# A change to a kernel

A Trainium2 kernel in raw Bass. Each change is traced through the code before it is run; then its result is given, and at the end why.

## The inputs

From the reference program:

~~~python
D_MODEL = 1024
BATCH = 1
SEQ = 256
DEPTH = 1
GRID_W = 64
CTX_LEN = 256
EPS = 1e-6
DN_HEADS = 4
DN_DK = 128
DN_DV = 128
DN_KEY = DN_HEADS * DN_DK
DN_VAL = DN_HEADS * DN_DV
DN_CONV = 3
CHUNK = 64
SC_WIDTH = 512
SC_CONV = 3
FN_GROUPS = 4
FN_GROUP_DIM = 128
FN_WIDTH = FN_GROUPS * FN_GROUP_DIM
N_BRANCH = 3
D_FF = ((8 * D_MODEL // 3 + 255) // 256) * 256
IN_SIZES = (2 * DN_KEY + DN_VAL, DN_VAL, 4 * DN_HEADS, 3 * SC_WIDTH, FN_WIDTH)
N_IN = 2 * DN_KEY + DN_VAL + DN_VAL + 4 * DN_HEADS + 3 * SC_WIDTH + FN_WIDTH
DEPTH_2 = 2
HEAD_DIM = 64
ROPE_BASE = 10000.0
CHUNK_2 = 128
D_RET = D_MODEL // 2
D_MLSTM = D_MODEL // 2
H_RET = D_RET // HEAD_DIM
H_MLSTM = D_MLSTM // HEAD_DIM
CONV_W = 3
AB_IN = 4 * D_RET + 4 * D_MLSTM + 4 * H_MLSTM
AB_SPLITS = tuple(int(s) for s in np.cumsum([D_RET] * 4 + [D_MLSTM] * 4))
H_ATTN = D_MODEL // HEAD_DIM
H_KV = 4
GQA_G = H_ATTN // H_KV
WINDOW = 128
BLK = 128
ATTN_IN = D_MODEL + 2 * H_KV * HEAD_DIM
def setup_inputs(seed=0):
    out = dict(first_inputs(seed))
    for name, value in second_inputs(seed + 1).items():
        if name != "x":
            out[name + "_2"] = value
    return out
def setup_inputs(seed=0):
    import zlib
    import numpy as np
    out = dict(_drawn_inputs(seed))
    spreads = {}
    factors = {'ctx': 12.032,
     'c_ctx': 20.693,
     'norm1_g': 6.198,
     'dn_a_log': 2.978,
     'dn_onorm_g': 35.307,
     'b_gate': 8.0,
     'norm2_g': 8.0,
     'final_g': 2.683,
     'norm_w_2': 5.555,
     'ret_norm_w_2': 8.0,
     'mlstm_conv_b_2': 64.0,
     'mlstm_norm_w_2': 46.26,
     'attn_q_norm_w_2': 21.458,
     'attn_k_norm_w_2': 8.0,
     'attn_sink_2': 8.0}
    for name, (base, spread) in spreads.items():
        noise = np.random.default_rng([zlib.crc32(name.encode()), seed]).standard_normal(out[name].shape)
        drawn = base * np.exp(spread * noise) if base else spread * noise
        out[name] = jnp.asarray(drawn.astype(out[name].dtype))
    for name, factor in factors.items():
        out[name] = (out[name] * factor).astype(out[name].dtype)
    return out
~~~

## The kernel

This version passes the check below. Parts that the changes do not touch are left out, as marked.

~~~python
import numpy as np
import concourse.bass as bass
import concourse.mybir as mybir
F32 = mybir.dt.float32
F32R = mybir.dt.float32r
ALU = mybir.AluOpType
ACT = mybir.ActivationFunctionType
AX = mybir.AxisListType
P = 128
D = 1024
KD = D // P
L = 256
T = 2 * L
# ... lines 14 to 43 left out
CALL, NCALL = _columns((("ident", P), ("mean_d", P), ("ones", P), ("mean_128", P), ("mean_64", P), ("big_f", P),
                        ("big_b", P)))
C1, NC1 = _columns((("lev_f", (LV - 1) * 64), ("lev_b", (LV - 1) * 64), ("id64", 64), ("dft_ch", 2 * P), ("dft_tok", 4 * L)))
C2, NC2 = _columns((("rope_c", L), ("rope_s", L), ("swap", P), ("dist_f", P), ("dist_b", P),
# ... lines 48 to 53 stand in the diff
    def add(*key):
        tile[key] = len(tile)
# ... lines 56 to 58 left out
        for key in keys:
# ... lines 60 to 65 left out
        for key in keys:
# ... lines 67 to 72 left out
        for key in keys:
# ... lines 74 to 78 left out
        for key in keys:
            entry(KD * P, [key])
    def use(keys):
        for key in keys:
# ... lines 83 to 86 left out
        for key in keys:
# ... lines 88 to 94 left out
    def mod(count=1):
        for _ in range(count):
            n = mods[0]
            if n < MODS:
                chunk("mod", n)
                direct([("modrow", n)])
            if 0 < n <= MODS:
                add("modcol", n - 1)
            mods[0] += 1
# ... lines 104 to 134 left out
    for j in range(6, 16):
        what, i = (("z", 0), ("scc", 0), ("sx", 0), ("sb", 0), ("fn", 0))[(j - 6) // 2][0], 2 * (j % 2)
# ... lines 137 to 145 stand in the diff
        add("ktok", c)
        add("vtok", c)
    for b, (gate, y) in enumerate((("g1", "ysc"), ("g2", "yfn"))):
# ... lines 149 to 189 left out
    entry(KD * P, [("g0", 5)])
# ... lines 191 to 196 stand in the diff
    mod(2)
# ... lines 198 to 235 left out
    for j in range(4):
        what, i = ("mq", "mk")[j // 2], 2 * (j % 2)
        if j:
# ... lines 239 to 247 stand in the diff
        split("w_ab", 10 + j, [("mo", 2 * j), ("mo", 2 * j + 1)])
# ... lines 249 to 267 left out
    for n in (6, 7):
# ... lines 269 to 279 stand in the diff
        split("w_abo", j, [("abo", 2 * j), ("abo", 2 * j + 1)])
# ... lines 281 to 283 left out
    load("w_at", 4, [("ak", 0), ("ak", 1)])
# ... lines 285 to 287 left out
    use([("ak", 0), ("ak", 1)])
    by_token("w_atv", 0, [("av", 0, c) for c in range(NC)])
    for i in range(2):
        add("akss", i)
    for i in range(2):
# ... lines 293 to 298 stand in the diff
                use([("aq", i)])
# ... lines 300 to 324 left out
def build(nc, dram, out):
# ... lines 326 to 329 left out
    def sb(name, shape, at=None, dt=F32):
        n = int(np.prod(shape[1:]))
        start = words[0] if at is None else at
        assert start + n <= limit, (name, start + n, limit)
        if at is None:
            words[0] += n
        return nc.alloc_sbuf_tensor_at(name, list(shape), dt, offset=base + 4 * start)
# ... lines 337 to 363 left out
    arena = words[0]
    def S(name):
        a, b = SMALL[name]
        return small[:, a:b]
    def CA(name):
        a, b = CALL[name]
        return call[:, a:b]
# ... lines 371 to 373 left out
    ident = CA("ident")
# ... lines 375 to 377 left out
    qk = sb("qk", [P, 8, T], arena)
# ... lines 379 to 391 left out
# ... lines 392 to 398 stand in the diff
    B["aT"] = sb("d_aT", [P, 2, 4, CH], spare)
    B["wT"] = B["A"]
# ... lines 401 to 405 left out
    B["qg"] = B["E"]
# ... lines 407 to 423 left out
    gb = sb("gb", [P, 4, T], arena + 14336)
    rout = sb("rout", [P, 4, T], arena + 16384)
    mout = sb("mout", [P, 4, T], arena + 18432)
# ... lines 427 to 441 left out
# ... lines 442 to 447 stand in the diff
# ... lines 448 to 456 left out
    msq = sb("msq", [P, 2, T], spare)
# ... lines 458 to 460 left out
    ak = sb("ak", [P, 2, T], arena + 2048)
# ... lines 462 to 467 left out
    asq = sb("asq", [P, 2, T], arena + 19456)
    ars = sb("ars", [P, 2, T], arena + 20480)
# ... lines 470 to 485 left out
    def sem(name):
        if name not in named:
            named[name] = nc.alloc_semaphore(name)
        return named[name]
    def full(eng, *key):
        eng.wait_ge(psum_full, tile[key] + 1)
    def evacuated(eng, *key):
        eng.wait_ge(bank_free[tile[key] % BANKS], tile[key] // BANKS + 1)
    def bank(*key):
        return ps[:, tile[key] % BANKS, :]
    def free(ins, *key):
        ins.then_inc(bank_free[tile[key] % BANKS], 1)
# ... lines 498 to 515 left out
        def link(ins):
            own[who] += 1
            ins.then_inc(s, 1)
            eng.wait_ge(s, own[who])
# ... lines 520 to 522 left out
    def vbf(i):
        return B["vb"][:, i].rearrange("p a b -> p (a b)")
    def softplus_act(act, link, name, r, midway=None):
# ... lines 526 to 533 left out
        V = nc.vector
# ... lines 535 to 544 left out
    def scan_dve(dve, src, dst, op, start, done):
        V = nc.vector
        for d in range(2):
            rr = slice(32 * d, 32 * d + 32)
# ... lines 549 to 551 left out
                ins = V.tensor_tensor_scan(dst[rr, tk][:, ::turn], CA("ones")[rr, :], src[rr, tk][:, ::turn], start,
                                           ALU.mult, op)
        ins.then_inc(sem(done), 1)
        dve.wait_ge(sem(done), 1)
    HALF = (slice(0, 64), slice(64, P))
# ... lines 557 to 570 left out
    def _(sp):
# ... lines 572 to 575 left out
        for n, ch in enumerate(chunks):
# ... lines 577 to 582 left out
            src = dram[ch["name"]][ch["i"]]
            sp.dma_start(raw[n % RAW][:, 0:src.shape[1]], src).then_inc(landed[n % RAW], 16)
# ... lines 585 to 598 left out
        link = linker(pool, "pool", pool_own)
# ... lines 600 to 607 left out
        for key in (("g1", 7), ("g2", 7)):
# ... lines 609 to 641 left out
    def _(pe):
# ... lines 643 to 645 left out
        def begin(*key):
            t = tile[key]
            assert t == nexts[0], (key, t, nexts[0])
            nexts[0] += 1
            if t >= BANKS:
                pe.wait_ge(bank_free[t % BANKS], t // BANKS)
            return ps[:, t % BANKS, :]
        def close(ins):
            ins.then_inc(psum_full, 1)
# ... lines 655 to 662 left out
        def dense(key, xh, xl, nk, cols, before=None):
# ... lines 664 to 696 left out
        def hdense(key, cols, first=None):
# ... lines 698 to 701 left out
        def mod_one():
# ... lines 703 to 706 left out
            if n < MODS:
                w = slot("mod", n)
                b = begin("modrow", n)
                for k in range(KD):
                    j = k % 4
                    o = SMALL["cvec"][0] + 16 * min(n // 24, 1) + 2 * k
                    ins = nc.tensor.matmul(b[32 * j:32 * j + 32, 0:256], small[:, o:o + 32],
                                           w[:, 256 * k:256 * k + 256], start=(k < 4), stop=(k >= 4),
                                           skip_group_check=True)
# ... lines 716 to 723 left out
        def mod(count=1):
            for _ in range(count):
                mod_one()
        def square_sum(name, k, src=sqh):
# ... lines 728 to 741 left out
        def spread(name):
# ... lines 743 to 745 left out
            for g in groups_of(name):
# ... lines 747 to 752 stand in the diff
            if m == KD - 1:
                square_sum(name, m - 1, src)
                square_sum(name, m, src)
# ... lines 756 to 809 left out
        for what in ("z", "scc", "sx", "sb", "fn"):
            for i in range(4):
                hdense((what, i), LAT)
# ... lines 813 to 819 stand in the diff
        b = begin("gt", 0)
        for c in range(NC):
            ins = nc.tensor.transpose(b[:, P * c:P * c + P], RM[:, P * c:P * c + P], ident)
        close(ins)
        for g in range(4):
# ... lines 825 to 827 left out
            for t in range(2):
# ... lines 829 to 834 stand in the diff
            for t in range(2):
# ... lines 836 to 838 left out
                                           start=(t + cs == 0), stop=(t + cs == 2))
# ... lines 840 to 846 stand in the diff
                for hd in range(4):
                    ins = nc.tensor.transpose(b[:, P * hd:P * hd + P], src[:, hd, P * c:P * c + P], ident)
                close(ins)
        for br, (gate, y, src) in enumerate((("g1", "ysc", scy), ("g2", "yfn", fy))):
# ... lines 851 to 858 left out
        for s in range(NC):
# ... lines 860 to 934 left out
                    ins = nc.tensor.matmul(b[near, 64 * i:64 * i + 64], B["A"][far, d, i, near],
                                           B["TT"][far, d, i, far], start=True, stop=True)
# ... lines 937 to 982 left out
            if s < 3:
                for n in two:
                    evacuated(pe, "V", n)
                    b = begin("U", n)
                    for i in hh:
                        ins = nc.tensor.matmul(b[:, P * i:P * i + P], B["kd"][:, n % 2, i, :], B["Y"][:, n % 2, i, :],
                                               start=True, stop=True)
                    close(ins)
# ... lines 991 to 1000 stand in the diff
# ... lines 1001 to 1005 left out
        for m in range(KD):
            dense(("wo", m), lambda k: mgh[:, k, :], lambda k: mgl[:, k, :], KD, slice(0, L),
# ... lines 1008 to 1016 left out
        for what, src, x in (("rswq", "rq", lq), ("rswk", "rk", lk)):
# ... lines 1018 to 1044 left out
        for s in range(NC):
# ... lines 1046 to 1068 left out
            if s < 3:
                pe.wait_ge(sem("r_kd"), 2 * s + 2)
                b = begin("RU", s)
                for d, c in enumerate((cf, cbk)):
                    for t in range(4):
                        for e, h in enumerate(HALF):
# ... lines 1075 to 1078 left out
        for j in range(4):
# ... lines 1080 to 1089 stand in the diff
            hdense(("mo", i), ALL)
# ... lines 1091 to 1094 left out
        for c in range(NC):
            ins = nc.tensor.transpose(b[:, P * c:P * c + P], scr[:, 5, CH * c:CH * c + CH], ident)
# ... lines 1097 to 1108 left out
        for s in range(NC):
# ... lines 1110 to 1148 left out
            for j in range(8):
                for d in range(2):
                    nc.tensor.matmul(b[32 * d:32 * d + 32, 0:P], K2("hot")[:, 7 - j:39 - j],
                                     PTm[d][:, 4 * (j % 2) + j // 2, :], start=(j == 0), stop=False,
                                     skip_group_check=True)
            for t in range(4):
                for d in range(2):
                    ins = nc.tensor.matmul(b[32 * d:32 * d + 32, 0:P], NS[:, d, t, :], qa[:, d, t, :], start=False,
                                           stop=(t == 3), skip_group_check=True)
            close(ins)
            if s < 3:
                for d, c in enumerate(cc):
                    n = 2 * s + d
                    b = begin("MU", n)
                    for t in range(4):
                        for e, h in enumerate(HALF):
                            ins = nc.tensor.matmul(b[h, 65 * t:65 * t + 65], kw[:, d, t, h], v_head(c, t, e, 65),
# ... lines 1166 to 1175 stand in the diff
                  (lambda k: pe.wait_ge(sem("rm_split"), k + 1)) if m == 0 else None)
# ... lines 1177 to 1181 left out
        hdense_pair([("ak", 0), ("ak", 1)], "c1")
# ... lines 1183 to 1189 stand in the diff
        def query_sums(i):
            pe.wait_ge(sem("q_sq"), i + 1)
            b = begin("aqss", i)
            for qt in range(2):
                ins = nc.tensor.matmul(b[:, 2 * qt:2 * qt + 2], asq[:, i % 2, P * qt:P * qt + P],
                                       CA("mean_64")[:, 0:P:64], start=True, stop=True)
            close(ins)
            evacuated(pe, "aq", i)
# ... lines 1198 to 1203 stand in the diff
        for i in (6, 7):
            query_sums(i)
        for u in range(-1, 16 + 2):
# ... lines 1207 to 1213 stand in the diff
                    close(nc.tensor.matmul(b[hf], aq[h, i, P * qt:P * qt + P], ak[h, i // 4, :],
# ... lines 1215 to 1243 left out
    def _(act):
        link = linker(act, "act", act_own)
        A = nc.scalar.activation
        eps = S("eps")
# ... lines 1248 to 1256 left out
        def mod(count=1):
            for _ in range(count):
                n = modn[0]
                modn[0] += 1
                if n < MODS:
                    full(act, "modrow", n)
                    free(A(modrow[:, n % 2, :], bank("modrow", n)[:, 0:256], ACT.Copy), "modrow", n)
# ... lines 1264 to 1280 left out
        def shift(name, nidx, nm_res):
            lay, sec = nidx // 2, 3 * (nidx % 2)
            for k in range(KD):
                act.wait_ge(sem(name + "_mul"), k + 1)
                for r, cc in nm_res:
                    v = 0 if r is res_l else 1
                    ins = A(h_hi[:, k, cc], hraw[:, k % 4, cc], ACT.Identity,
                            bias=mods[:, lay, 8 * sec + k, v:v + 1])
# ... lines 1289 to 1299 left out
        def final_squares(k):
            A(sqh[:, k, L:T], res_l[:, k, :], ACT.Square)
            A(sqh[:, k, 0:L], res_l[:, k, :], ACT.Square, scale=S("fing")[:, k:k + 1]).then_inc(sem("b1_sq"), 1)
# ... lines 1303 to 1338 left out
        A(S("cvec"), S("cvec"), ACT.Silu).then_inc(sem("cst_ready"), 1)
# ... lines 1340 to 1367 left out
        A(rows[0:64, 0, :], bank("ba", 0)[0:64, :], ACT.Identity, bias=S("dtb")[0:64, :]).then_inc(sem("dsp_x"), 1)
# ... lines 1369 to 1373 left out
        for what in ("z", "scc", "sx", "sb", "fn"):
            for i in range(4):
                if i % 2 and what != "z":
# ... lines 1377 to 1381 left out
                    A(sqr[:, m % 2, :], qk[:, m, :], ACT.Square).then_inc(sem("l2_sq"), 1)
# ... lines 1383 to 1389 left out
                elif what == "fn":
                    full(act, "fn", i)
                    evacuated(act, "sx", i)
# ... lines 1393 to 1402 stand in the diff
# ... lines 1403 to 1415 left out
        for c in range(NC):
# ... lines 1417 to 1425 stand in the diff
                ahead(gate, m)
                full(act, gate, m)
                free(A(dst[:, m, :], bank(gate, m)[:, 0:L], ACT.Sigmoid, bias=S("bgate")[:, off + m:off + m + 1]),
                     gate, m)
        def open_gate(m):
            full(act, "g0", m)
            free(A(ogate[:, m, :], bank("g0", m)[:, 0:L], ACT.Sigmoid, bias=S("bgate")[:, m:m + 1]), "g0", m)
        for s in range(NC):
            cs = chunk_of(s)
            lat = s >= 2
            for d in range(2):
# ... lines 1437 to 1448 left out
                A(B["E"][:, d], B["E"][:, d], ACT.Exp, scale=-1.0).then_inc(sem("D"), 1)
            mod(4)
            for lv in range(1, LV):
# ... lines 1452 to 1459 left out
                if lat and lv == 1:
                    for d in range(2):
                        n = 2 * s + d
                        act.wait_ge(sem("E2"), n - 3)
                        A(B["E"][:, d], B["E"][:, d], ACT.Exp, scale=-1.0).then_inc(sem("DT"), 1)
                if lat and lv == 2:
                    for d in range(2):
                        n = 2 * s + d
                        evacuated(act, "KQ", n)
                        A(B["E"][:, d], GRb[:, d], ACT.Exp).then_inc(sem("eGR"), 1)
# ... lines 1470 to 1477 left out
            for d in range(2):
                n = 2 * s + d
                full(act, "V", n)
                free(A(B["Y"][:, d], bank("V", n).rearrange("p (h e) -> p h e", h=4), ACT.Copy), "V", n)
        for i in range(2):
            if i == 0:
                evacuated(act, "O", 7)
            A(B["vb"][:, i].rearrange("p (h a) b -> p h (a b)", h=2), oacc[:, 2 * i:2 * i + 2, :],
# ... lines 1486 to 1492 stand in the diff
# ... lines 1493 to 1507 left out
        A(rc[:, 64:P], bank("ss", "b1")[:, 64:P], ACT.Sqrt, bias=eps).then_inc(sem("fin_eps"), 1)
# ... lines 1509 to 1536 left out
        for i in range(4):
            ahead("rg", i)
            full(act, "rg", i)
# ... lines 1540 to 1554 stand in the diff
                act.wait_ge(sem("mconv_sum"), m - 2)
# ... lines 1556 to 1559 left out
        def conv_silu(m):
            dst = lq[:, m, :] if m < 4 else lk[:, m - 4, :]
            act.wait_ge(sem("mconv_sum"), m + 1)
            A(dst.rearrange("p (r w) -> p r w", r=2),
              cy2[:, m % 2, 0:2 * (L + 1)].rearrange("p (r w) -> p r w", r=2)[:, :, 0:L], ACT.Silu,
              bias=S("mcb")[:, m:m + 1]).then_inc(sem("mconv_done"), 1)
        for m in range(9):
# ... lines 1567 to 1577 stand in the diff
                conv_silu(m - 1)
# ... lines 1579 to 1582 left out
        A(scr[0:64, 4, :], bank("mg", 0)[0:64, :], ACT.Identity, bias=S("gateb")[0:64, :])
        free(A(scr[0:64, 1, :], bank("mg", 0)[64:P, :], ACT.Copy), "mg", 0)
        evacuated(act, "mg", 0)
        A(scr[0:64, 0, :], scr[0:64, 1, :], ACT.Identity, bias=S("gatef")[0:64, :]).then_inc(sem("mlf_x"), 1)
        softplus_act(act, link, "mlf", scr[0:64, 0:4, :])
        values("mv")
        act.wait_ge(sem("rout_ready"), 4)
# ... lines 1590 to 1598 left out
        for s in range(NC):
# ... lines 1600 to 1620 left out
            full(act, "MD", s)
# ... lines 1622 to 1630 stand in the diff
        for k in range(KD):
            if k >= 4:
                act.wait_ge(sem("mout_ready"), k - 3)
            A(rmh[:, k, :], (rout if k < 4 else mout)[:, k % 4, :], ACT.Copy).then_inc(sem("rm_hi"), 1)
# ... lines 1635 to 1644 left out
        for i in range(2):
            ahead("ak", i)
            full(act, "ak", i)
            A(asq[:, i, :], bank("ak", i), ACT.Square).then_inc(sem("k_sq"), 1)
            free(A(ak[:, i, :], bank("ak", i), ACT.Copy, scale=S("knw")), "ak", i)
# ... lines 1650 to 1652 left out
            free(A(va[:, c], bank("av", 0, c)[:, 0:256].rearrange("p (t e) -> p t e", t=2), ACT.Copy), "av", 0, c)
# ... lines 1654 to 1660 stand in the diff
        for i in range(8):
# ... lines 1662 to 1665 left out
            A(asq[:, i % 2, 0:L], bank("aq", i)[:, 0:L], ACT.Square).then_inc(sem("q_sq"), 1)
            free(A(aq[:, i, :], bank("aq", i)[:, 0:L], ACT.Copy, scale=S("qnw")), "aq", i)
# ... lines 1668 to 1671 left out
        for u in range(16 + 2):
            if u == 1:
                mod(3)
            if u < 16:
                act.wait_ge(sem("s_ready"), u + 1)
                t4 = tin4[:, u % 3, :]
                for hf in range(2):
                    A(sc3[:, u % 3, hf, :], sc3[:, u % 3, hf, :], ACT.Exp, bias=t4[:, 2 + hf:3 + hf],
                      accum_out=t4[:, 4 + hf:5 + hf])
                    ins = A(t4[:, 6 + hf:7 + hf], S("sink")[:, 2 * (u // 2) + hf:2 * (u // 2) + hf + 1], ACT.Exp,
                            bias=t4[:, 2 + hf:3 + hf])
# ... lines 1683 to 1701 left out
    def _(dve):
        link = linker(dve, "dve", dve_own)
        V = nc.vector
# ... lines 1705 to 1712 left out
        def mod(count=1):
            for _ in range(count):
                n = modn[0]
                modn[0] += 1
                if 0 < n <= MODS:
                    n -= 1
                    full(dve, "modcol", n)
                    lay, c = n // 24, n % 24
                    o = 48 * lay + 2 * c
                    bias = S("bmod")[:, o:o + 2].unsqueeze(2).to_broadcast([P, 2, 2])
                    free(V.tensor_tensor(mods[:, lay, 2 * c:2 * c + 2, :],
                                         bank("modcol", n)[:, 0:4].rearrange("p (m v) -> p m v", m=2), bias,
                                         ALU.add), "modcol", n)
                    if c in (7, 19):
                        evacuated(dve, "modcol", n)
                        i = 2 * lay + (c == 19)
                        sec = 1 if c == 7 else 4
                        g = S("gain")[:, 8 * i:8 * i + 8].unsqueeze(2).to_broadcast([P, KD, 2])
                        link(V.scalar_tensor_tensor(coef[:, i], mods[:, lay, 8 * sec:8 * sec + 8, :], 1.0, g,
                                                    ALU.add, ALU.mult))
        def inverse(name):
            rows_n = group_rows(name)
            evacuated(dve, "ss", name)
            V.reciprocal(rc[rows_n, :], rc[rows_n, :]).then_inc(sem(name + "_rc"), 1)
# ... lines 1737 to 1809 left out
        for m in range(12):
# ... lines 1811 to 1814 left out
            conv(cy[:, m % 2, :], cb[:, m % 3, :], S("dconv")[:, 3 * m:3 * m + 3], 516).then_inc(sem("conv_sum"), 1)
# ... lines 1816 to 1819 left out
        r = rows[0:64, :, :]
        tmp = sqr[0:64, 0, :]
        softplus_dve(dve, link, "dsp", r, tmp)
        link(V.scalar_tensor_tensor(r[:, 3, :], r[:, 0, :], 0.0, r[:, 3, :], ALU.max, ALU.add))
        evacuated(dve, "ba", 0)
# ... lines 1825 to 1834 stand in the diff
                if i % 2:
                    if what == "scc":
                        l2norm(i // 2)
# ... lines 1838 to 1842 left out
        for i in range(4):
# ... lines 1844 to 1854 left out
            if i % 2:
                l2norm(2 + i // 2)
        for i in range(4):
            ahead("sb", i)
            full(dve, "sb", i)
            free(V.tensor_tensor(scy[:, i, :], bank("sb", i)[:, 0:L], scy[:, i, :], ALU.mult), "sb", i)
            if i % 2:
                l2norm(4 + i // 2)
        for i in range(4):
# ... lines 1864 to 1874 stand in the diff
        gates("g1")
# ... lines 1876 to 1889 left out
        for s in range(NC):
# ... lines 1891 to 1911 left out
                    ins = V.scalar_tensor_tensor(B["A"][:, d, i], bank("KK", n)[:, P * i:P * i + P], be,
                                                 B["E"][:, d, i], ALU.mult, ALU.mult)
# ... lines 1914 to 1917 left out
                    ins = V.tensor_tensor(Xc[h, d, 0], B["A"][h, d, :, h], mask, ALU.mult)
                ins.then_inc(sem("x0_ready"), 1)
                for h in HALF:
                    ins = V.tensor_copy(Ac[h, d], B["A"][h, d, :, h])
# ... lines 1922 to 1955 left out
                    ins = V.tensor_tensor(B["kd"][:, d], ktok[:, c], kds, ALU.mult)
# ... lines 1957 to 1986 left out
            for d in range(2):
# ... lines 1988 to 1990 left out
                V.tensor_tensor(B["X"][:, d], ktok[:, c], bx, ALU.mult).then_inc(sem("kbg_ready"), 1)
            if lat:
                for d in range(2):
# ... lines 1994 to 1996 left out
                    src = bank("O", n).rearrange("p (h e) -> p h e", h=4)
                    if s == 2:
                        free(V.tensor_copy(dst, src), "O", n)
                    else:
                        if d == 0:
                            evacuated(dve, "O", 5)
                        free(V.tensor_tensor(dst, dst, src, ALU.add), "O", n)
# ... lines 2004 to 2012 left out
# ... lines 2013 to 2022 stand in the diff
# ... lines 2023 to 2061 left out
        for what, x, rdy in (("rswq", lq, "rq_ready"), ("rswk", lk, "rk_ready")):
            for i in range(4):
# ... lines 2064 to 2070 left out
                V.tensor_tensor(x[:, i, L:T], x[:, i, L:T], t, ALU.add).then_inc(sem(rdy), 1)
                q += 1
        dve.wait_ge(sem("rk_ready"), 4)
        for key in [("rv", half, c) for half in range(2) for c in range(NC)] + [("rg", 0)]:
# ... lines 2075 to 2082 left out
        for s in range(NC):
# ... lines 2084 to 2105 left out
            for what, d in jobs:
# ... lines 2107 to 2109 left out
                src = bank(what, s).rearrange("p (t e) -> p t e", t=4)
# ... lines 2111 to 2113 left out
                else:
                    evacuated(dve, "RO" if d == 1 else "RB", s - 1)
                    free(V.tensor_tensor(dst, dst, src, ALU.add), what, s)
            if s > 0:
                mod()
            if s < 3:
                full(dve, "RU", s)
                for d in range(2):
                    for t in range(4):
                        o = 256 * d + 64 * t
# ... lines 2124 to 2136 stand in the diff
            evacuated(dve, what, i)
            if m >= 2:
# ... lines 2139 to 2150 stand in the diff
        link(V.scalar_tensor_tensor(x[:, 0, :], x[:, 0, :], 0.0, x[:, 3, :], ALU.min, ALU.subtract))
# ... lines 2152 to 2162 left out
        for s in range(NC):
            for d, c in enumerate(chunk_of(s)):
                rr = slice(32 * d, 32 * d + 32)
# ... lines 2166 to 2193 left out
        for s in range(NC):
# ... lines 2195 to 2243 left out
            for d, c in enumerate(cc):
                rr = slice(32 * d, 32 * d + 32)
                ins = V.tensor_tensor(den[rr, :], den[rr, :], eN[rr, CH * c:CH * c + CH], ALU.max)
            link(ins)
# ... lines 2248 to 2254 stand in the diff
            dve.wait_ge(sem("rm_hi"), k + 1)
            if k == 0:
                dve.wait_ge(sem("mout_ready"), 4)
            V.tensor_tensor(rml[:, k, :], (rout if k < 4 else mout)[:, k % 4, :], rmh[:, k, :].bitcast(F32),
                            ALU.subtract).then_inc(sem("rm_split"), 1)
        def project(what, lay, halves):
            for m in range(KD):
                ahead(what, m, depth=min(SPLIT, KD + 2 - m))
                full(dve, what, m)
                for r, cc in halves:
                    v = 0 if r is res_l else 1
                    src = bank(what, m)[:, cc] if len(halves) == 2 else bank(what, m)[:, 0:L]
# ... lines 2267 to 2283 left out
            return V.tensor_tensor(x, x, t, ALU.add)
# ... lines 2285 to 2295 stand in the diff
            evacuated(dve, "aqss", i)
            link(V.reciprocal(rq[:, i, :], rq[:, i, :]))
# ... lines 2298 to 2410 left out
def layout(a):
    f = np.float32
    sm = np.zeros((P, NSMALL), f)
    def put(name, value, rows=slice(None)):
# ... lines 2415 to 2447 left out
    heads = [8 * (i // 4) + 4 * e + i % 4 for i in range(8) for e in range(2)]
# ... lines 2449 to 2496 left out
def kernel(**inputs):
# ... lines 2498 to 2501 left out
    for name, a in layout({k: np.asarray(v) for k, v in inputs.items()}).items():
        a = np.ascontiguousarray(a)
        arrays["in_" + name] = a
        dram[name] = nc.dram_tensor("in_" + name, a.shape, mybir.dt.from_np(a.dtype), kind="ExternalInput").ap()
# ... lines 2506 to 2510 left out
~~~

## The check

Each version is built for the chip and then run in the instruction-level simulator with its race detector on. The run must end, and the outputs must be finite and agree with the reference within bounds. A version can fail by a data race, a semaphore race, a deadlock, NaN or inf, wrong values, a read of memory that it has not written, or a refusal by the build. The simulator fills memory that was never written with NaN and refuses most reads of bytes that still belong to an earlier tile.

## Change 1, to the kernel above

~~~diff
--- before.py
+++ after.py
@@ -48,6 +48,9 @@
                     ("keep_f", P), ("keep_b", P), ("pos_f", P), ("pos_b", P), ("pair", 8 * P), ("hot", 40)))
 def sprinkled(nm, j):
     return {"1": (2, 4, 8, 10, 14, 18, 20), "2": (2,)}.get(nm, ()).count(j)
+RETENTION_NORM = ((), (("rss", 0),), (("rss", 1), ("rsp", 0), ("rss", 2)), (("rsp", 1), ("rss", 3), ("rsp", 2)))
+MLSTM_NORM = ((("mss", 0), ("mss", 1), ("msp", 0)),
+              (("mss", 2), ("msp", 1), ("mss", 3), ("msp", 2), ("msp", 3)))
 ALL_POOL = ("z", "scc", "sx", "sb", "fn", "mg", "mv", "mo")
 def make_plan():
     tile, chunks, entries, entry_of, fences = {}, [], [], {}, []
@@ -137,9 +140,13 @@
         split("w_in", j, [(what, i), (what, i + 1)])
         if j >= 8:
             add("l2", j - 8)
+        if j >= 9:
+            add("l2s", j - 9)
     add("gt", 0)
     for g in range(4):
         add("fch", g)
+        if g == 0:
+            add("l2s", 7)
     for g in range(4):
         add("ftk", g)
     for c in range(NC):
@@ -191,6 +198,8 @@
     add("oss", 0)
     add("oss", 1)
     use([("g0", 5)])
+    add("osp", 0)
+    add("osp", 1)
     split("w_gate", 11, [("g0", 6), ("g0", 7)])
     fence()
     load("w_o", 0, [("wo", 0), ("wo", 1)])
@@ -239,9 +248,10 @@
             split("w_ab", 6 + j, [(what, i), (what, i + 1)])
         else:
             use([(what, i), (what, i + 1)])
-        for i in ((), (0,), (1, 2), (3,))[j]:
-            add("rss", i)
+        for key in RETENTION_NORM[j]:
+            add(*key)
     split("w_mg", 0, [("mg", 0)])
+    add("rsp", 3)
     for half in range(2):
         by_token("w_abv", 2 + half, [("mv", half, c) for c in range(NC)])
     for j in range(2):
@@ -269,11 +279,11 @@
         add("MX", n)
     load("w_abo", 0, [("abo", 0), ("abo", 1)])
     mod(2)
-    add("mss", 0)
-    add("mss", 1)
+    for key in MLSTM_NORM[0]:
+        add(*key)
     mod()
-    add("mss", 2)
-    add("mss", 3)
+    for key in MLSTM_NORM[1]:
+        add(*key)
     mod()
     use([("abo", 0), ("abo", 1)])
     for j in range(1, 4):
@@ -293,6 +303,9 @@
         add("aksw", i)
     for j in range(4):
         split("w_at", j, [("aq", 2 * j)])
+        if j == 0:
+            add("aksp", 0)
+            add("aksp", 1)
         entry(KD * P, [("aq", 2 * j + 1)])
         for i in (2 * j, 2 * j + 1):
             if i % 2:
@@ -392,7 +405,7 @@
     sgate = sb("sgate", [P, KD, L], a2 + 2600)
     rows = sb("rows", [P, 4, T], arena + 8192)
     sqr = sb("sqr", [P, 2, T], arena + 10240)
-    l2r = sb("l2r", [P, 2, T], arena + 11264)
+    l2c = sb("l2c", [P, 2, P], arena + 11264)
     DB = ("A", "Tm", "TT", "X", "Y", "vb", "kd")
     B = {name: sb("d_" + name, [P, 2, 4, CH], a2 + 1024 * i) for i, name in enumerate(DB)}
     B["E"] = sb("d_E", [P, 2, 4, CH], arena + 8192)
@@ -442,6 +455,7 @@
     rM = sb("rM", [P, T], spare)
     rAE = sb("rAE", [P, T], spare + 512)
     rNM = sb("rNM", [P, T], arena + 21504)
+    hrc = sb("hrc", [P, 2, P], arena + 21504)
     Ctok = sb("Ctok", [P, NC, P], h_at + 1536)
     aR = sb("aR", [P, 2, 4, P], h_at + 2048)
     den = sb("den", [P, P], h_at + 3072)
@@ -747,6 +761,30 @@
                 ins = nc.tensor.matmul(group_tokens(name, b, g), ident[rn, 32 * g:32 * g + 1].to_broadcast([rn.stop - rn.start, P]),
                                        group_cols(name, rc[rn, :]), start=True, stop=True)
             close(ins)
+        def group_sums(key, w, src):
+            b = begin(*key)
+            for g in range(4):
+                ins = nc.tensor.matmul(b[32 * g:32 * g + 32, 0:P], w, src[:, P * g:P * g + P], start=True, stop=True,
+                                       skip_group_check=True)
+            close(ins)
+        def group_spread(key, src, heads=1):
+            b = begin(*key)
+            for g in range(4):
+                o = 32 * g
+                if heads == 1:
+                    w = ident[:, o:o + 1].to_broadcast([P, P])
+                else:
+                    w = ident[:, o:o + 32:16].unsqueeze(2).to_broadcast([P, 2, 64])
+                ins = nc.tensor.matmul(b[:, P * g:P * g + P], w, src, start=True, stop=True)
+            close(ins)
+        def head_norm(key):
+            name, i = key
+            if name in ("rss", "mss"):
+                pe.wait_ge(sem("rsq" if name == "rss" else "msq"), i + 1)
+                group_sums(key, CA("mean_64")[:, 48:80], msq[:, i % 2, :])
+            else:
+                pe.wait_ge(sem(name + "_inv"), i + 1)
+                group_spread(key, hrc[:, i % 2, :], 2)
         def behind(name, m, src=sqh):
             if m >= 2:
                 square_sum(name, m - 2, src)
@@ -813,7 +851,10 @@
                 if i % 2:
                     if what != "z":
                         pe.wait_ge(sem("l2_sq"), m + 1)
-                        close(nc.tensor.matmul(begin("l2", m), CA("ones"), sqr[:, m % 2, :], start=True, stop=True))
+                        group_sums(("l2", m), CA("ones")[:, 0:32], sqr[:, m % 2, :])
+                        if m > 0:
+                            pe.wait_ge(sem("l2_inv"), m)
+                            group_spread(("l2s", m - 1), l2c[:, (m - 1) % 2, :])
                         m += 1
         pe.wait_ge(sem("c1_in"), 16)
         pe.wait_ge(sem("RM_ready"), 1)
@@ -829,6 +870,9 @@
                 ins = nc.tensor.matmul(b[:, 256 * t:256 * t + 256], fnT[:, g, P * t:P * t + P], K1("dft_ch"),
                                        start=True, stop=True)
             close(ins)
+            if g == 0:
+                pe.wait_ge(sem("l2_inv"), 8)
+                group_spread(("l2s", 7), l2c[:, 1, :])
         for g in range(4):
             evacuated(pe, "fch", g)
             b = begin("ftk", g)
@@ -840,7 +884,7 @@
             close(ins)
         for c in range(NC):
             if c == 0:
-                pe.wait_ge(sem("qk_ready"), 8)
+                evacuated(pe, "l2s", 7)
                 pe.wait_ge(sem("conv_done"), 12)
             for what, src in (("ktok", qk[:, 4:8, :]), ("vtok", vT[:])):
                 b = begin(what, c)
@@ -991,10 +1035,13 @@
         hdense(("g0", 4), LAT)
         for i in range(2):
             pe.wait_ge(sem("o_sq"), i + 1)
-            b = begin("oss", i)
-            close(nc.tensor.matmul(b, CA("mean_128"), vbf(i), start=True, stop=True))
+            group_sums(("oss", i), CA("mean_128")[:, 0:32], vbf(i))
         for m in range(5, KD):
             hdense(("g0", m), LAT)
+            if m == 5:
+                for i in range(2):
+                    pe.wait_ge(sem("o_inv"), i + 1)
+                    group_spread(("osp", i), B["kd"][:, i, 0, :])
         mod(2)
         pe.wait_ge(sem("ydn_in"), 4)
         for m in range(KD):
@@ -1080,10 +1127,10 @@
             what, i = ("mq", "mk")[j // 2], 2 * (j % 2)
             hdense((what, i), ALL)
             hdense((what, i + 1), ALL)
-            for i in ((), (0,), (1, 2), (3,))[j]:
-                pe.wait_ge(sem("rsq"), i + 1)
-                close(nc.tensor.matmul(begin("rss", i), CA("mean_64"), msq[:, i % 2, :], start=True, stop=True))
+            for key in RETENTION_NORM[j]:
+                head_norm(key)
         hdense(("mg", 0), ALL)
+        head_norm(("rsp", 3))
         for half in range(2):
             by_token("mv", half)
         for i in range(4):
@@ -1166,10 +1213,12 @@
                                                    start=True, stop=True)
                     close(ins)
         spread_dens(3)
-        for i in range(4):
-            mod((2, 0, 1, 0)[i])
-            pe.wait_ge(sem("msq"), i + 1)
-            close(nc.tensor.matmul(begin("mss", i), CA("mean_64"), msq[:, i % 2, :], start=True, stop=True))
+        mod(2)
+        for key in MLSTM_NORM[0]:
+            head_norm(key)
+        mod()
+        for key in MLSTM_NORM[1]:
+            head_norm(key)
         mod()
         for m in range(KD):
             dense(("abo", m), lambda k: rmh[:, k, :], lambda k: rml[:, k, :], KD, ALL,
@@ -1183,7 +1232,7 @@
         by_token("av", 0)
         for i in range(2):
             pe.wait_ge(sem("k_sq"), i + 1)
-            close(nc.tensor.matmul(begin("akss", i), CA("mean_64"), asq[:, i, :], start=True, stop=True))
+            group_sums(("akss", i), CA("mean_64")[:, 48:80], asq[:, i, :])
         for i in range(2):
             evacuated(pe, "ak", i)
             close(nc.tensor.matmul(begin("aksw", i)[:, 0:L], K2("swap"), ak[:, i, L:T], start=True, stop=True))
@@ -1198,6 +1247,10 @@
             close(nc.tensor.matmul(begin("aqsw", i)[:, 0:L], K2("swap"), aq[:, i, :], start=True, stop=True))
         for i in range(8):
             hdense(("aq", i), LAT)
+            if i == 0:
+                for z in range(2):
+                    pe.wait_ge(sem("k_inv"), z + 1)
+                    group_spread(("aksp", z), ars[:, z, 0:P], 2)
             if i >= 2:
                 query_sums(i - 2)
                 mod()
@@ -1207,7 +1260,7 @@
             if u + 1 < 16:
                 i, qt = (u + 1) // 2, (u + 1) % 2
                 if u + 1 in (0, 8):
-                    pe.wait_ge(sem("ak_ready"), 1 + i // 4)
+                    evacuated(pe, "aksp", i // 4)
                 pe.wait_ge(sem("aq_ready"), i + 1)
                 b = [begin("as", u + 1, hf) for hf in range(2)]
                 for hf, h in enumerate(HALF):
@@ -1393,10 +1446,8 @@
                     free(A(fnT[:, i, :], bank("fn", i)[:, 0:L], ACT.Copy), "fn", i)
                 if i % 2:
                     if what != "z":
-                        if m >= 2:
-                            act.wait_ge(sem("qk_ready"), m - 1)
                         full(act, "l2", m)
-                        free(A(l2r[:, m % 2, :], bank("l2", m), ACT.Sqrt, bias=eps), "l2", m)
+                        free(A(l2c[:, m % 2, :], bank("l2", m)[:, 0:P], ACT.Sqrt, bias=eps), "l2", m)
                         m += 1
         ahead("g1", 0)
         full(act, "gt", 0)
@@ -1417,9 +1468,8 @@
             for what, dst in (("ktok", ktok), ("vtok", vtok)):
                 full(act, what, c)
                 free(A(dst[:, c], bank(what, c).rearrange("p (h e) -> p h e", h=4), ACT.Copy), what, c)
-        act.wait_ge(sem("qk_ready"), 8)
+        evacuated(act, "l2s", 7)
         act.wait_ge(sem("RM_ready"), 1)
-        full(act, "l2", 7)
         full(act, "vtok", NC - 1)
         for gate, off, dst in (("g1", 8, gate0), ("g2", 16, sgate)):
             for m in range(8):
@@ -1486,7 +1536,7 @@
               ACT.Square).then_inc(sem("o_sq"), 1)
         for i in range(2):
             full(act, "oss", i)
-            free(A(B["kd"][:, i].rearrange("p a b -> p (a b)"), bank("oss", i), ACT.Sqrt, bias=eps), "oss", i)
+            free(A(B["kd"][:, i, 0, :], bank("oss", i)[:, 0:P], ACT.Sqrt, bias=eps), "oss", i)
         for m in range(4, KD):
             ahead("g0", m)
             open_gate(m)
@@ -1540,15 +1590,15 @@
             free(A(gb[:, i, :], bank("rg", i), ACT.Silu), "rg", i)
         mod(3)
         act.wait_ge(sem("cb2_zero"), 1)
-        def head_norm(x, sq, ssname, rdy, steps=range(5)):
+        def head_norm(x, sq, ssname, steps=range(5)):
             for i in steps:
                 if i < 4:
                     if i >= 2:
-                        act.wait_ge(sem(rdy), i - 1)
+                        full(act, ssname, i - 2)
                     A(msq[:, i % 2, :], x[:, i, :], ACT.Square).then_inc(sem(sq), 1)
                 if i >= 1:
                     full(act, ssname, i - 1)
-                    free(A(msq[:, (i - 1) % 2, :], bank(ssname, i - 1), ACT.Sqrt, bias=eps), ssname, i - 1)
+                    free(A(hrc[:, (i - 1) % 2, :], bank(ssname, i - 1)[:, 0:P], ACT.Sqrt, bias=eps), ssname, i - 1)
         def conv_rows(m):
             what, i = (("mq", m), ("mk", m - 4))[m // 4]
             if m >= 3:
@@ -1567,11 +1617,11 @@
             if m == 4:
                 evacuated(act, "RB", 3)
                 evacuated(act, "RO", 3)
-                head_norm(rout, "rsq", "rss", "rout_ready", (0, 1))
+                head_norm(rout, "rsq", "rss", (0, 1))
             if m == 6:
-                head_norm(rout, "rsq", "rss", "rout_ready", (2, 3))
+                head_norm(rout, "rsq", "rss", (2, 3))
             if m == 8:
-                head_norm(rout, "rsq", "rss", "rout_ready", (4,))
+                head_norm(rout, "rsq", "rss", (4,))
             if m < 8:
                 conv_rows(m)
             if m >= 1:
@@ -1622,9 +1672,9 @@
             free(A(den[0:64, :], bank("MD", s)[0:64, 0:P], ACT.Abs), "MD", s)
         mod(2)
         evacuated(act, "MX", 7)
-        head_norm(mout, "msq", "mss", "mout_ready", range(3))
+        head_norm(mout, "msq", "mss", range(3))
         mod()
-        head_norm(mout, "msq", "mss", "mout_ready", range(3, 5))
+        head_norm(mout, "msq", "mss", range(3, 5))
         ahead("abo", 0, depth=2)
         mod()
         act.wait_ge(sem("rout_ready"), 4)
@@ -1654,7 +1704,7 @@
         ahead("aq", 0)
         for i in range(2):
             full(act, "akss", i)
-            free(A(ars[:, i, :], bank("akss", i), ACT.Sqrt, bias=eps), "akss", i)
+            free(A(ars[:, i, 0:P], bank("akss", i)[:, 0:P], ACT.Sqrt, bias=eps), "akss", i)
         def query_root(i):
             full(act, "aqss", i)
             free(A(rq[:, i, :], bank("aqss", i)[:, 0:4], ACT.Sqrt, bias=S("eps64"), scale=64.0), "aqss", i)
@@ -1825,10 +1875,14 @@
         link(V.tensor_scalar(r[:, 0, :], r[:, 3, :], tiny[0:64, 0:1], -1.0, ALU.mult, ALU.mult))
         scan_dve(dve, rows[0:64, 0, :], RM[0:64, :], ALU.add, 0.0, "RM_ready")
         def l2norm(m):
-            evacuated(dve, "l2", m)
-            link(V.reciprocal(l2r[:, m % 2, :], l2r[:, m % 2, :]))
-            V.scalar_tensor_tensor(qk[:, m, :], qk[:, m, :], P ** -0.5 if m < 4 else 1.0, l2r[:, m % 2, :],
-                                   ALU.mult, ALU.mult).then_inc(sem("qk_ready"), 1)
+            if m < 8:
+                evacuated(dve, "l2", m)
+                V.reciprocal(l2c[:, m % 2, :], l2c[:, m % 2, :]).then_inc(sem("l2_inv"), 1)
+            if m > 0:
+                i = m - 1
+                full(dve, "l2s", i)
+                free(V.scalar_tensor_tensor(qk[:, i, :], qk[:, i, :], P ** -0.5 if i < 4 else 1.0, bank("l2s", i),
+                                            ALU.mult, ALU.mult), "l2s", i)
         for what in ("z", "scc"):
             for i in range(4):
                 ahead(what, i)
@@ -1864,11 +1918,11 @@
             ahead("fn", i)
             if i % 2:
                 l2norm(6 + i // 2)
+        l2norm(8)
         ahead("g1", 0)
         dve.wait_ge(sem("eG"), 1)
         link(V.tensor_tensor(tiny[:, 96:128].rearrange("p (c x) -> p c x", c=NC),
                              tiny[:, 64:96].rearrange("p (c x) -> p c x", c=NC), GT[:, :, 64:72], ALU.mult))
-        full(dve, "l2", 7)
         def gates(gate):
             for m in range(KD):
                 ahead(gate, m)
@@ -2013,10 +2067,13 @@
         ahead("g0", 5)
         for i in range(2):
             evacuated(dve, "oss", i)
-            rr = B["kd"][:, i].rearrange("p (h a) b -> p h (a b)", h=2)
-            link(V.reciprocal(rr, rr))
+            V.reciprocal(B["kd"][:, i, 0, :], B["kd"][:, i, 0, :]).then_inc(sem("o_inv"), 1)
+        for i in range(2):
+            full(dve, "osp", i)
             o = oacc[:, 2 * i:2 * i + 2, :]
-            link(V.scalar_tensor_tensor(o, o, S("onorm"), rr, ALU.mult, ALU.mult))
+            free(V.scalar_tensor_tensor(o, o, S("onorm"), bank("osp", i).rearrange("p (h t) -> p h t", h=2),
+                                        ALU.mult, ALU.mult), "osp", i)
+            evacuated(dve, "osp", i)
             V.tensor_tensor(o, o, zsave[:, 2 * i:2 * i + 2, :], ALU.mult).then_inc(sem("ydn_in"), 2)
             ahead("g0", 6 + i, depth=1)
         ahead("wo", 0, depth=2)
@@ -2124,13 +2181,17 @@
                         ins = V.scalar_tensor_tensor(Sr[:, d, t], Sr[:, d, t], tin2[:, 32 + 2 * t + d:33 + 2 * t + d],
                                                      bank("RU", s)[:, o:o + 64], ALU.mult, ALU.add)
                 free(ins, "RU", s)
-        def head_gain(x, ssname, gain, rdy, tiles=range(4)):
-            for i in tiles:
-                evacuated(dve, ssname, i)
-                link(V.reciprocal(msq[:, i % 2, :], msq[:, i % 2, :]))
-                link(V.scalar_tensor_tensor(x[:, i, :], x[:, i, :], gain[:, i:i + 1], msq[:, i % 2, :],
-                                            ALU.mult, ALU.mult))
-                V.tensor_tensor(x[:, i, :], x[:, i, :], gb[:, i, :], ALU.mult).then_inc(sem(rdy), 1)
+        def head_root(ssname, spname, i):
+            evacuated(dve, ssname, i)
+            V.reciprocal(hrc[:, i % 2, :], hrc[:, i % 2, :]).then_inc(sem(spname + "_inv"), 1)
+        def head_gain(x, spname, gain, rdy, i):
+            full(dve, spname, i)
+            free(V.scalar_tensor_tensor(x[:, i, :], x[:, i, :], gain[:, i:i + 1], bank(spname, i),
+                                        ALU.mult, ALU.mult), spname, i)
+            evacuated(dve, spname, i)
+            V.tensor_tensor(x[:, i, :], x[:, i, :], gb[:, i, :], ALU.mult).then_inc(sem(rdy), 1)
+        def retention_gain(i):
+            head_gain(rout, "rsp", S("retn"), "rout_ready", i)
         for m in range(8):
             what, i = (("mq", m), ("mk", m - 4))[m // 4]
             ahead(what, i)
@@ -2139,12 +2200,21 @@
                 dve.wait_ge(sem("mconv_done"), m - 1)
             conv(cy2[:, m % 2, :], cb2[:, m % 3, :], S("mconv")[:, 3 * m:3 * m + 3], 513)\
                 .then_inc(sem("mconv_sum"), 1)
-            if m in (3, 5, 7):
-                head_gain(rout, "rss", S("retn"), "rout_ready", {3: (0,), 5: (1, 2), 7: (3,)}[m])
+            if m == 3:
+                head_root("rss", "rsp", 0)
+            if m == 5:
+                head_root("rss", "rsp", 1)
+                retention_gain(0)
+                head_root("rss", "rsp", 2)
+            if m == 7:
+                retention_gain(1)
+                head_root("rss", "rsp", 3)
+                retention_gain(2)
         for i in range(4):
             dve.wait_ge(sem("mconv_done"), i + 5)
             V.tensor_scalar(lk[:, i, :], lk[:, i, :], 0.125, None, ALU.mult).then_inc(sem("mk_ready"), 1)
         ahead("mg", 0)
+        retention_gain(3)
         x = scr[0:64, :, :]
         softplus_dve(dve, link, "mlf", x[:, 0:4, :], x[:, 5, :])
         dve.wait_ge(sem("mlf_ln"), 1)
@@ -2248,7 +2318,11 @@
             V.reciprocal(den[0:64, :], den[0:64, :]).then_inc(sem("den_inv"), 1)
         outputs(3)
         mod(2)
-        head_gain(mout, "mss", S("mn"), "mout_ready")
+        for i in range(5):
+            if i < 4:
+                head_root("mss", "msp", i)
+            if i > 0:
+                head_gain(mout, "msp", S("mn"), "mout_ready", i - 1)
         ahead("abo", 0, depth=2)
         mod(2)
         for k in range(KD):
@@ -2285,11 +2359,14 @@
         for key in [("ak", 0), ("ak", 1)] + [("av", 0, c) for c in range(NC)] + [("aq", 0)]:
             ahead(*key)
         for z in range(2):
+            evacuated(dve, "akss", z)
+            V.reciprocal(ars[:, z, 0:P], ars[:, z, 0:P]).then_inc(sem("k_inv"), 1)
+        for z in range(2):
             link(rotate(ak[:, z, L:T], ("aksw", z), z))
-            evacuated(dve, "akss", z)
-            link(V.reciprocal(ars[:, z, :], ars[:, z, :]))
-            V.tensor_tensor(ak[:, z, :], ak[:, z, :], ars[:, z, :], ALU.mult).then_inc(sem("ak_ready"), 1)
             ahead("aq", z)
+        for z in range(2):
+            full(dve, "aksp", z)
+            free(V.tensor_tensor(ak[:, z, :], ak[:, z, :], bank("aksp", z), ALU.mult), "aksp", z)
         for i in range(8):
             if i < 6:
                 ahead("aq", i + 2)
~~~

### Trace

1. Hunks in order.
- Plan tables: tiles `l2s`, `osp`, `rsp`, `msp`, `aksp` join the PSUM order.
- Layout: `l2r` [P,2,512] becomes `l2c` [P,2,128] at the same offset. `hrc` [P,2,128] goes at `arena + 21504`, over `rNM`.
- PE: helpers `group_sums`, `group_spread`, `head_norm`, and their calls for l2, oss, rss/rsp, mss/msp, akss/aksp. `qk_ready` and `ak_ready` waits become `evacuated` waits.
- ACT: square roots on [:, 0:P] only. `head_norm` waits `full(ssname, i - 2)` where it waited `rdy`.
- DVE: reciprocals on [P,128] raise `l2_inv`, `o_inv`, `rsp_inv`, `msp_inv`, `k_inv`. The multiplies read PSUM and free the bank.

2. Arithmetic of the helpers. `group_sums` puts the sums of tokens 128g..128g+127 in rows 32g..32g+31, columns 0:128. Four matmuls with `start=True` hit four different quadrants of one bank. By the Trainium skill's PSUM page the bit clear covers only the quadrants written, so none disturbs another, and all 128 rows are written before ACT reads `[:, 0:P]`.

For `mean_64` columns 48:80, 16 columns fall in the first head's half and 16 in the second's, so rows 32g+0..15 hold head 0 and 32g+16..31 head 1. `ident[:, o:o+32:16]` takes columns 32g and 32g+16, each repeated 64 times, so output partitions 0-63 get head 0 and 64-127 head 1. Output columns P*g are group g's tokens, which inverts the layout. The other products are zero times finite, since every row of `hrc`, `l2c`, `ars` and `kd[:, i, 0, :]` was written. The values agree.

3. Legality. The moving operand is [128,128] fp32 in SBUF and the output 128 columns of one bank. The stationary operand has 128 columns, in the two-head case as [P,2,64] with a zero step. It is an ordinary pattern whose partitions come from dim 0; the builder's view of a three-dimensional stationary operand is not printed. Each DVE multiply that reads PSUM has one SBUF tensor and one PSUM tensor, within the one-PSUM-input rule. `hrc` is 256 words inside `rNM`'s 512, so the arena does not grow.

4. Does the l2 tile order satisfy `assert t == nexts[0]`? The plan for j=8 gives scc0, scc1, l2 0; j=9 gives scc2, scc3, l2 1, l2s 0; j=15 ends with l2 7, l2s 6; then gt, fch 0, l2s 7, fch 1. PE emits `l2 m`, then `l2s m-1` when m > 0, and `l2s 7` after the close of fch 0. Equal.

5. l2 buffers and waits. DVE `l2norm(0)` does reciprocal 0 (`l2_inv`=1). `l2norm(1)` does reciprocal 1, then waits `full l2s 0`, which PE emits after l2 1 on `l2_inv` >= 1. For m=4, PE waits 4, met by reciprocals 0..3. At the end PE waits 8, raised by `l2norm(7)`, before DVE's `l2norm(8)` waits l2s 7. No cycle.

Can ACT overwrite `l2c[0]` for m=2 while l2s 0 reads it? ACT first waits `full l2 2`. PE emits l2s 0 before l2 2, and the skill states that matmuls complete in program order, so the removed `qk_ready` wait is replaced.

`ktok` now waits `evacuated(pe, "l2s", 7)`. Does that cover the earlier `qk` tiles? With fn 2 as tile n, l2s 6 is n+3, whose bank ftk 1 (n+11) takes; l2s 5 (n-1) is followed by fch 1 (n+7). PE's own `begin` has waited on those frees. DVE's dropped `full l2 7` is implied by its wait on the later tile l2s 7.

6. Output norm. Plan: oss 0, oss 1, g0 5, osp 0, osp 1, g0 6, g0 7; PE the same. Both reciprocals precede any `full osp` wait, so PE's `o_inv` 1 and 2 are met before DVE blocks. `kd[:, i, 0, :]` is one 128-word row. `bank("osp", i)` split as (h 2, t 256) matches `vbf(i)`'s two heads of 256 tokens. The second multiply rereads `o` after `evacuated(dve, "osp", i)`, which is DVE's own completion. Closed.

7. Retention by hand. PE order: mq0..3 with rss0 after mq3; mk0, mk1, rss1, rsp0, rss2; mk2, mk3, rsp1, rss3, rsp2; mg, rsp3. The plan lists `RETENTION_NORM` at the same j and `rsp 3` after mg.
- ACT m=4: squares 0 and 1 (`rsq`=2), full rss0, root into `hrc[0]`. DVE m=3 then inverts it.
- PE: rss1 (`rsq`>=2), rsp0 (`rsp_inv`>=1), then rss2 needs `rsq`=3.
- ACT m=6 step 2 waits full rss0, squares (3), takes root 1. Step 3 squares (4) and waits rss2 before writing `hrc[0]`. PE runs rsp0 before rss2, so the old contents have been read.
- DVE m=5: root 1, gain 0, root 2. PE j=3: rsp1 (2), rss3 (`rsq`=4), rsp2 (3). ACT m=8 writes `hrc[1]` after rss3, which follows rsp1.
- DVE m=7: gain 1, root 3, gain 2; gain 3 comes after the `lk` loop, once mg and rsp3 are emitted.

Could the conv waits close a loop? ACT m=5's `conv_silu(4)` needs `mconv_sum` 5, from DVE m=4, which waits `mconv_done` 3. DVE m=7 waits `mconv_done` 6, given at ACT m=6. It does not block.

Banks, with mq0 as 0: rsp1 (12) reuses rss0, mg (15) rss1, rsp3 (16) rsp0, freed at DVE m=5. No cycle.

8. mLSTM. Plan and PE: mod(2), mss0, mss1, msp0, mod, mss2, msp1, mss3, msp2, msp3, mod. ACT does steps 0-2, mod, steps 3-4; `hrc[0]` is rewritten after mss2 (past msp0), `hrc[1]` after mss3 (past msp1). Does the middle mod's modcol, which DVE frees only after all gains, block PE? With mod tiles two each and mss0 as a, that modcol is a+4; its bank next serves a+12, the first abo tile, after msp3 (a+9). The mss2, msp1 and mss3 banks are the first mod(2)'s, freed by DVE before `head_root`. It does not block.

9. `hrc` against `rNM`. In retention the last PE read is rsp3, and DVE waits `full rsp 3` in gain 3 before its mLSTM softplus work. In mLSTM, ACT writes `hrc` only after `evacuated(act, "MX", 7)` and `full mss 0`. The lines writing and reading `rNM`, and other buffers possibly at 21504, are left out; no printed line conflicts.

10. Keys. Plan and PE: akss, aksw, aq0, aksp0, aksp1, aq1. DVE raises `k_inv` to 2 before rotating, so PE's wait is met. Normalising after rotation scales a head's token uniformly, as before. Scores wait `evacuated aksp` 0 at u+1=0 and 1 at u+1=8. `asq` is rewritten for queries only after ACT's full waits on akss. Closed.

11. No fault follows from the printed lines. The riskiest new access is ACT's reuse of `hrc[i % 2]` under PE's spread read; `full(act, ssname, i - 1)` closes it, since the spread two steps back precedes that sum in PE order. What remains is the unseen occupancy of arena 21504 and the builder's view of the [P,2,64] operand. The forecast is a pass.

Verdict before the run: it passes the check (chance of passing: 85 in 100).

### Result

The version was refused by the build.

~~~text
AssertionError: matmul: the stationary operand (lhsT) lowers to [[896, 128], [16, 2], [0, 64]], which must be a [K, M] pattern with exactly one free dimension (got 3 dims including the partition dim); slice or rearrange lhsT so its free dims merge (the compiler back end: "RHS AP can only have one free dimension")
  line 655, in build: @block.tensor
  line 1131, in _: head_norm(key)
  line 787, in head_norm: group_spread(key, hrc[:, i % 2, :], 2)
  line 778, in group_spread: ins = nc.tensor.matmul(b[:, P * g:P * g + P], w, src, start=True, stop=True)
~~~

## Trying a fix

The build refuses the stationary operand of `group_spread` in its two-head form. `ident[:, o:o + 32:16].unsqueeze(2).to_broadcast([P, 2, 64])` lowers to `[[896, 128], [16, 2], [0, 64]]`: 128 partitions at a row step of 896, two columns 16 apart, and each repeated 64 times. Steps 16 and 0 cannot merge, so two free dimensions remain where one is allowed. Steps 3 and 11 left this open. The first such call is for `rsp`; `msp` and `aksp` use the same line. A repair has to supply the same 128 weight columns in operands with one free dimension. Two broadcasts of one column each, 64 wide, do this: column `32g` into partitions 0-63 and `32g + 16` into 64-127. Mending the helper cures all three callers without another constant or buffer.

~~~diff
--- before.py
+++ after.py
@@ -772,9 +772,8 @@
             for g in range(4):
                 o = 32 * g
-                if heads == 1:
-                    w = ident[:, o:o + 1].to_broadcast([P, P])
-                else:
-                    w = ident[:, o:o + 32:16].unsqueeze(2).to_broadcast([P, 2, 64])
-                ins = nc.tensor.matmul(b[:, P * g:P * g + P], w, src, start=True, stop=True)
+                n = P // heads
+                for e in range(heads):
+                    w = ident[:, o + 16 * e:o + 16 * e + 1].to_broadcast([P, n])
+                    ins = nc.tensor.matmul(b[n * e:n * e + n, P * g:P * g + P], w, src, start=True, stop=True)
             close(ins)
         def head_norm(key):
~~~

Each stationary operand now has one free dimension of step 0 and count 64, the form the one-head calls already passed with at 128. The two outputs lie in separate quadrants, at partitions 0 and 64, and nothing accumulates. `close(ins)` still follows the last matmul, so one increment per tile remains and the tile order is unchanged. The left-out users of arena 21504 and the later waits, hidden so far by the refusal, are the remaining risk. Chance of passing: 85 in 100.

The patched version failed with a data race.

~~~text
RaceCondition: Single-core race (core 0)
WRITE(hrc_140) without proper synchronization with prior op WRITE(cy2_136) which is DVE instruction #825, but this WRITE is only synchronized with DVE instructions through #821.
Prior Instruction I-19065 : DVE TensorScalarPtr wait:S[dve_own]>=90 out=[dt.float32@cy2_136_set+520:[[1040, 128], [1, 513]]] in=[dt.float32@cb2_135_set+2:[[1560, 128], [1, 513]], dt.float32@small_58_set+344:[[400, 128], [1, 1]], dt.float32@cy2_136_set+520:[[1040, 128], [1, 513]]] op0=AluOpType.mult reverse0=False op1=AluOpType.add reverse1=False apply_transpose=False is_tensor_scalar_addr=False is_scalar_tensor_tensor=True is_tensor_tensor_scan=False negate_second_output=False  update:S[mconv_sum]++1
[cut]
~~~

### A second try, on top of the first

The first fault is gone: the build now passes, and an overlap that the refusal hid shows. ACT's WRITE to `hrc` is not ordered after DVE instruction #825, a convolution that writes 513 words of `cy2` from word 520. So `hrc` at `arena + 21504` shares words with `cy2`, whose placement is left out. The line `hrc = sb("hrc", [P, 2, P], arena + 21504)` set it off; both buffers are live in the retention loop, so a wait alone would not save the sums. Each root needs room free of other live data. `msq[:, i % 2, 0:P]` held roots before and is spent once sum i has been read. Square i + 2 must then wait for spread i. At ACT m == 6 that would put `rsp` 1 behind `mk` 2 and 3, so it moves before them.

~~~diff
--- before.py
+++ after.py
@@ -49,5 +49,5 @@
 def sprinkled(nm, j):
     return {"1": (2, 4, 8, 10, 14, 18, 20), "2": (2,)}.get(nm, ()).count(j)
-RETENTION_NORM = ((), (("rss", 0),), (("rss", 1), ("rsp", 0), ("rss", 2)), (("rsp", 1), ("rss", 3), ("rsp", 2)))
+RETENTION_NORM = ((), (("rss", 0),), (("rss", 1), ("rsp", 0), ("rss", 2), ("rsp", 1)), (("rss", 3), ("rsp", 2)))
 MLSTM_NORM = ((("mss", 0), ("mss", 1), ("msp", 0)),
               (("mss", 2), ("msp", 1), ("mss", 3), ("msp", 2), ("msp", 3)))
@@ -456,5 +456,4 @@
     rAE = sb("rAE", [P, T], spare + 512)
     rNM = sb("rNM", [P, T], arena + 21504)
-    hrc = sb("hrc", [P, 2, P], arena + 21504)
     Ctok = sb("Ctok", [P, NC, P], h_at + 1536)
     aR = sb("aR", [P, 2, 4, P], h_at + 2048)
@@ -470,4 +469,5 @@
     mraw = sb("mraw", [P, 2, 4, P], h_at + 6144)
     msq = sb("msq", [P, 2, T], spare)
+    hrc = msq[:, :, 0:P]
     rmh = sb("rmh", [P, 8, T], arena, F32R)
     rml = sb("rml", [P, 8, T], arena + 4096, F32R)
@@ -1594,5 +1594,5 @@
                 if i < 4:
                     if i >= 2:
-                        full(act, ssname, i - 2)
+                        full(act, ssname[0] + "sp", i - 2)
                     A(msq[:, i % 2, :], x[:, i, :], ACT.Square).then_inc(sem(sq), 1)
                 if i >= 1:
~~~

The roots leave `cy2` for words that `msq` already owned, and the new wait puts square i + 2 after spread i and hence after its reciprocal. PE reaches `rsp` 1 from ACT step 2 and DVE root 1 alone, so step 3 is not circular; `msp` 0 and 1 are likewise reached. Both plan and PE take the order from one table, and `rsp` 1 takes the bank of `mq` 2. Left-out later users of `spare` remain the risk, since PE now reads there last. Chance of passing: 82 in 100.

The patched version passed the check.

The pass confirms one free dimension per operand and roots clear of `cy2`; no run tested the move of `rsp` 1 alone, nor was the patched version run on a chip. It cures both faults but gives up an overlap: square i + 2 now waits for spread i. Two slips: "would not save the sums" should name the roots and inverses, which `hrc` holds; "DVE root 1 alone" omits root 0 and the freed banks.

## Why change 1 failed

First fault: outside DoubleRow the builder allows a stationary operand one free dimension, and two adjacent ones like these merge only if the outer step equals the inner step times the inner count. Here that is 16 against 64 × 0. The one-head form leaves a single step-0 dimension. Before the change, `CA("mean_64")` did sum and spread in one matmul.

Second fault: a buffer placed by hand may share words only with buffers whose lifetimes do not cross its own. `rNM` serves mLSTM work, so its address was no proof of free room in the retention loop, where DVE's convolutions write `cy2` and ACT's write of a root is not ordered after them. Before the change the roots went back into `msq`, and the `rout_ready` wait held the next square until DVE had used them.

Keeping the roots in `msq` brings that need back, with `full` on the spread tile in place of `rout_ready`.

On a chip. The build refuses this version, so no program exists and nothing reaches a chip.

The trace in hindsight. Step 3 called the two-head operand "an ordinary pattern whose partitions come from dim 0" and went on without lowering it. A legal partition dimension does not make a legal stationary operand. The steps 16 and 0 stand in the printed line, and the one-head line beside it showed the form already in use. Step 2 checked only the operand's values.

Step 9 compared `hrc` with `rNM` and stopped at "no printed line conflicts". The question was which buffers are live in the retention loop, where `hrc` is new. The placement of `cy2` is left out, so the overlap could not be derived, but `cy2` is written between the steps that step 7 listed, and its address was an open condition.

Step 11 named both doubts, yet ranked the reuse of `hrc[i % 2]` as the riskiest access and forecast a pass at 85. Step 8 has a harmless slip: by its own count the bank that msp1 takes held a `modrow` tile, which ACT's `mod` frees, not DVE.

To carry over. When a change builds a matmul's stationary operand from a strided slice plus a broadcast, write out its step and count pairs and check that the free dimensions merge into one: the outer step must equal the inner step times the inner count. When a change places a buffer by hand, list every buffer live at those words during each phase that uses it, and count an unseen placement as a risk.
